# A change to a kernel

A Trainium2 kernel in raw Bass. Each change is traced through the code before it is run; then its result is given, and at the end why.

## The inputs

From the reference program:

~~~python
D_MODEL = 1024
BATCH = 1
SEQ = 512
DEPTH = 1
MIX_WIDTH = D_MODEL
CONV_WIDTH = MIX_WIDTH // 2
CONV_GROUPS = 8
CONV_K = 3
MLSTM_HEADS = 4
MLSTM_V_DIM = (MIX_WIDTH - CONV_WIDTH) // MLSTM_HEADS
MLSTM_QK_DIM = MLSTM_V_DIM // 2
CHUNK = 128
D_FF = 2816
FFN_RESIDUAL_SCALE = 0.5
EPS = 1e-6
NEG_INF = -1e30
IN_SIZES = (CONV_WIDTH, CONV_WIDTH, CONV_WIDTH,
            MLSTM_HEADS * MLSTM_QK_DIM, MLSTM_HEADS * MLSTM_QK_DIM,
            MLSTM_HEADS * MLSTM_V_DIM, MLSTM_HEADS * MLSTM_V_DIM,
            2 * MLSTM_HEADS, 2 * MLSTM_HEADS)
W_IN_COLS = sum(IN_SIZES)
N_HEADS = 16
HEAD_DIM = D_MODEL // N_HEADS
D_ATTN = N_HEADS * HEAD_DIM
BLOCK_Q = 128
SB_SCALE = HEAD_DIM ** -0.5
POOL_WINDOWS = (2, 4, 8, 16)
N_POOL_GROUPS = len(POOL_WINDOWS)
D_POOL = D_MODEL
POOL_GROUP_DIM = D_POOL // N_POOL_GROUPS
SPLITS = (D_ATTN, D_ATTN, D_ATTN, D_ATTN, D_POOL, D_POOL, D_MODEL, D_MODEL)
IN_COLS = sum(SPLITS)
_drawn_inputs = setup_inputs
def setup_inputs(seed=0):
    out = dict(first_inputs(seed))
    for name, value in second_inputs(seed + 1).items():
        if name != "x":
            out[name + "_2"] = value
    return out
def setup_inputs(seed=0):
    import zlib
    import numpy as np
    out = dict(_drawn_inputs(seed))
    spreads = {}
    factors = {'conv_b': 4.475,
     'gate_i_bias': 8.0,
     'mlstm_norm': 3.189,
     'norm_ffn2_post': 3.614,
     'norm_gain_2': 8.0,
     'b_ada_2': 8.0,
     'pool_scale_2': 8.0}
    for name, (base, spread) in spreads.items():
        noise = np.random.default_rng([zlib.crc32(name.encode()), seed]).standard_normal(out[name].shape)
        drawn = base * np.exp(spread * noise) if base else spread * noise
        out[name] = __import__('jax').numpy.asarray(drawn.astype(out[name].dtype))
    for name, factor in factors.items():
        out[name] = (out[name] * factor).astype(out[name].dtype)
    return out
~~~

## The kernel

This version passes the check below. Parts that the changes do not touch are left out, as marked.

~~~python
import concourse.bass as bass
from concourse import mybir
from contextlib import ExitStack
fp32 = mybir.dt.float32
f32r = mybir.dt.float32r
bf16 = mybir.dt.bfloat16
ALU = mybir.AluOpType
ACT = mybir.ActivationFunctionType
AX = mybir.AxisListType
P = 128
T = 512
TB = T // P
D = 1024
KD = D // P
FF = 2816
KF = FF // P
SLOT = 2048
# ... lines 18 to 20 left out
ORDER = [7, 6, 5, 4, 0, 1, 2, 3]
PAIR = [6, 4, 0, 2]
COLS = slice(0, T // 2), slice(T // 2, T)
HEADS = 4
DK = 64
DV = 128
# ... lines 27 to 31 left out
NFO = KF // 2
PLAIN = (2, 2)
SEVEN = tuple(NFO - n for n in PLAIN)
PLAIN_AT, SEVEN_AT = (0, PLAIN[0]), (0, SEVEN[0])
# ... lines 36 to 81 left out
ADA = 3 * D // 4
# ... lines 83 to 91 left out
ATT_DVE = {0: [("Q", 0, 0), ("sum", 1), ("gate",), ("Q", 0, 1), ("lo", 0, 0), ("V",)], 1: [("Q", 0, 2)],
# ... lines 93 to 96 left out
class Chain:
    def __init__(self, engine, sem):
        self.engine, self.sem, self.base, self.n, self.i, self.per = engine, sem, 0, 0, None, 0
    def enter(self, i, per, start=0):
        self.base, self.n, self.i, self.per = self.base + self.n - start * per, 0, i, per
    def leave(self, end):
        assert self.n == self.per, self.n
        self.base, self.n, self.i = self.base + end * self.per, 0, None
    def link(self, instruction):
        self.n += 1
        at = self.base + self.n
        if self.i is not None:
            at = self.i * self.per + at
        instruction.then_inc(self.sem, 1)
        self.engine.wait_ge(self.sem, at)
def program(nc, a, out):
    with ExitStack() as ctx:
# ... lines 114 to 116 left out
        def sem(name):
            return ctx.enter_context(nc.semaphore(name))
        xT = sb("xT", [P, KD, T])
        ah = sb("ah", [P, KD, T], f32r)
        al = sb("al", [P, KD, T], f32r)
        raw = [sb(f"raw{i}", [P, SLOT]) for i in range(2)]
        wh = [sb(f"wh{i}", [P, SLOT], f32r) for i in range(2)]
        wl = [sb(f"wl{i}", [P, SLOT], f32r) for i in range(2)]
        sq = sb("sq", [P, 2, T])
        rstd = sb("rstd", [P, T])
        r4 = sb("r4", [P, TB])
        acc = sb("acc", [P, T])
        scrap = sb("scrap", [P, 4])
        tt = sb("tt", [P, 2, T])
        ident = sb("ident", [P, P])
# ... lines 132 to 134 left out
        identb = sb("identb", [P, P], bf16)
        maskS = sb("maskS", [P, P], bf16)
        zero1 = sb("zero1", [P, 1])
        par_rows = sb("par_rows", [P, P])
        par = sb("par", [P, P])
# ... lines 140 to 162 left out
        with ExitStack() as phase:
            xtok = sb("xtok", [P, TB, D], where=phase)
# ... lines 165 to 233 left out
        sb2, m1, p2, m2, sz = tt, tt, sq, sq, h7
        pvl, v2 = acc, rstd
        ps = ctx.enter_context(nc.psum_tensor("ps", [P, 8, T], fp32))
        raw_full = [sem(f"raw_full{i}") for i in range(2)]
        hi_done, lo_done, hi_front = sem("hi_done"), sem("lo_done"), sem("hi_front")
        raw_first, hi_first, lo_first = sem("raw_first"), sem("hi_first"), sem("lo_first")
        slot_used = sem("slot_used")
# ... lines 241 to 246 stand in the diff
        x_odd = sem("x_odd")
        sq_done, acc_step, sum_done = sem("sq_done"), sem("acc_step"), sem("sum_done")
        var_done, rstd_done, rb_done = sem("var_done"), sem("rstd_done"), sem("rb_done")
        bank_done = sem("bank_done")
        gt_done = sem("gt_done")
        t_done, ah_done, a_ready = sem("t_done"), sem("ah_done"), sem("a_ready")
        silu_done, hid_ready = sem("silu_done"), sem("hid_ready")
# ... lines 254 to 285 left out
        vectors = [("norm_ffn1_pre", 8), ("norm_ffn1_post", 8), ("norm_mix_pre", 8), ("norm_mix_post", 8),
                   ("norm_ffn2_pre", 8), ("norm_ffn2_post", 8), ("norm_gain_2", 8), ("final_gain_2", 8),
                   ("c_2", 8), ("b_ada_2", 24), ("pool_scale_2", 8), ("conv_w", 12), ("conv_b", 4), ("mlstm_norm", 4)]
        col, n_par = {}, 0
# ... lines 290 to 292 left out
        def pcol(name, k):
            return par[:, col[name] + k:col[name] + k + 1]
        def load_vectors(engine, names, loaded):
            for name, rows in names:
                at = col[name]
                engine.dma_start(par_rows[at:at + rows, :], flat(a[name]).rearrange("(r p) -> r p", p=P)).then_inc(loaded, 16)
# ... lines 299 to 314 left out
        R_F1, R_MO, R_F2, R_OUT = 0, NFO, NFO + 4, 2 * NFO + 4
        HALVED = {1: 0, 3: 1}
        BANKS = {0: 0, 1: 15, 2: 30, 3: 37}
        def whole(o, last, j):
# ... lines 319 to 331 stand in the diff
        def span(direction, b):
            return (b * P, T) if direction == 0 else (0, (b + 1) * P)
# ... lines 334 to 347 left out
        def by_pair(ap):
            return ap.rearrange("p (c t) -> p c t", c=2)
# ... lines 350 to 352 left out
            return E[:, h, c // 2, COLS[c % 2]]
        def gained_pair(o, h, q):
# ... lines 355 to 360 stand in the diff
            return al[:, 2 * (j % 2):2 * (j % 2) + 2, :]
        def xg(f, k):
            return hid[:, (10, 4)[f] + k if k < KD // 2 else (10, 8)[f] + k, :]
        def xg_quarter(f, h, half):
            at = ((10, 14), (4, 12))[f][half]
            return hid[:, at:at + 4, COLS[h]]
        def raw_of(f, name):
            tile = raw[(BASE_IN[f] + (name[2] == "1")) % 2]
# ... lines 369 to 377 left out
        def moving_of(name):
            low, high = slice(0, KD // 2), slice(KD // 2, KD)
            if name in ("B11", "T2"):
                return ah[:, low, COLS[name == "T2"]], al[:, low, COLS[name == "T2"]]
            if name in ("B21", "T4"):
                return ah[:, high, COLS[name == "T4"]], al[:, high, COLS[name == "T4"]]
            n = {"T1": 0, "T3": 1, "B22": 2}[name]
            return sh[:, n, :, :], sl[:, n, :, :]
        spare = nc.dram_tensor("spare", (64, T), fp32, kind="Internal").ap()
# ... lines 387 to 395 stand in the diff
            def load_two(n, left, right):
                w = raw[n % 2][:, :].rearrange("p (k c) -> p k c", k=KD)
                sp.dma_start(w[:, :, 0:P], left).then_inc(raw_full[n % 2], 16)
                sp.dma_start(w[:, :, P:2 * P], right).then_inc(raw_full[n % 2], 16)
            def ffn(base_in, w_in, base_out, w_out):
                if base_in:
                    sp.wait_ge(lo_done, base_in - 1)
                    load(base_in, w_in[:, :, 0:CB])
                else:
# ... lines 405 to 410 stand in the diff
                f = 1 if base_in else 0
                with sp.Fori(1, PLAIN[f]) as i:
                    gate, up = sp.snap(i * CB), sp.snap(i * CB + FF)
                    sp.wait_ge(lo_done, i * 2 + (base_in - 1))
                    load(base_in, w_in[:, :, bass.ds(gate, CB)])
                    sp.wait_ge(lo_done, i * 2 + base_in)
                    load(base_in + 1, w_in[:, :, bass.ds(up, CB)])
# ... lines 418 to 480 left out
            with sp.Fori(1, 5) as c:
                at = [sp.snap(c * CB + (c0 - CB)) for c0 in (6 * D, 0, 7 * D, 0)]
                for j, w in enumerate((WHI, WBA, WHI, WBB)):
                    sp.wait_ge(lo_done, c * 4 + (S_FIN + j - 5))
                    load(S_FIN + j, w[:, :, bass.ds(at[j], CB)])
            for j in range(4):
                sp.wait_ge(lo_done, S_OUT + j - 1)
# ... lines 488 to 494 left out
        double = {S_MIX + j for j, s in enumerate(MIXER) if s[1] == "qk"} | set(range(S_ATT, S_POOL + 2))
        landed = {}
        for n in range(S_END):
            landed[n] = landed.get(n - 2, 0) + 16 * (2 if n in double else 1)
        @block.gpsimd
# ... lines 500 to 507 stand in the diff
            for w in range(4):
# ... lines 509 to 517 stand in the diff
                                    pattern=[[-1, P]], channel_multiplier=1)
            nc.gpsimd.affine_select(out=maskS[:], in_=maskS[:], compare_op=ALU.is_ge, fill=NEG, base=-1,
                                    pattern=[[-1, P]], channel_multiplier=1).then_inc(const_done, 1)
            pool.dma_start(gw[:, :, :], WMI[:, :, GO:GO + 16]).then_inc(gates_in, 16)
            pool.wait_ge(par_cols, 1)
            for d in range(2):
# ... lines 524 to 535 stand in the diff
                        c = PAIR[q]
# ... lines 537 to 543 stand in the diff
            for b in range(2):
                ada_load(0, b)
            with pool.Fori(1, 4) as i:
# ... lines 547 to 574 left out
            for j in range(1, KD - 1, 2):
                k = ORDER[j]
                pool.wait_ge(t_done, 8 * T_OF[5] + j + 1)
                nc.gpsimd.tensor_tensor(xT[:, k, :], tt[:, j % 2, :], xT[:, k, :], ALU.add).then_inc(x_odd, 1)
            for h in range(2):
                for q in range(1, 4 - h):
                    pool.wait_ge(sq_done, 8 * 7 + 4 * h + q + 1)
                    if q > 1:
                        pool.wait_ge(acc_step, ACC[7] + 4 * h + q - 1)
                    nc.gpsimd.tensor_tensor(facc[:, h, :], fsq[:, 4 * h, :] if q == 1 else facc[:, h, :], fsq[:, 4 * h + q, :],
                                            ALU.add).then_inc(acc_step, 1)
                if h == 0:
                    pool.wait_ge(acc_step, ACC[7] + 3)
                    nc.gpsimd.tensor_tensor(fold[:, COLS[0]], facc[:, 0, COLS[0]], facc[:, 0, COLS[1]], ALU.add).then_inc(acc_step, 1)
# ... lines 589 to 595 stand in the diff
                if n >= 2:
                    act.wait_ge(slot_used, i * 2 + (n - 1))
                nc.scalar.activation(wh[n % 2][:], raw[n % 2][:], ACT.Copy).then_inc(hi_done, 1)
            def squares(stage, ready, banks=False):
                for j, k in enumerate(ORDER):
                    ready(j, k)
                    if stage == 6:
                        target = sq6(j)
                    elif j >= 2:
                        act.wait_ge(acc_step, ACC[stage] + max(1, j - 2))
                    elif stage:
                        act.wait_ge(*((acc_step, ACC[stage]) if j == 0 else (sum_done, NORM[stage])))
                    if stage != 6:
                        target = sq[:, j % 2, :]
                    source = xT[:, k, :] if not banks else ps[:, k, :] if k < 7 else h7[:]
                    nc.scalar.activation(target, source, ACT.Square).then_inc(sq_done, 1)
            def root(stage, h=None):
                act.wait_ge(var_done, NORM[stage] + (h or 0) + 1)
                part = r4[:] if h is None else r4[:, 2 * h:2 * h + 2]
                nc.scalar.activation(part, part, ACT.Sqrt).then_inc(rstd_done, 1)
            def load_root(n):
                nc.scalar.activation(scrap[:, n:n + 1], zero1[:], ACT.Sqrt)
            def pre_norm(stage, pre, x_stage, shift=False):
                squares(stage, lambda j, k: act.wait_ge(*((x_ready, XB[x_stage] + j // 2 + 1) if j % 2 == 0 else (x_odd, XO[x_stage] + j // 2 + 1))))
                root(stage)
                for j, k in enumerate(ORDER):
                    act.wait_ge(t_done, 8 * T_OF[stage] + j + 1)
                    if shift:
# ... lines 624 to 635 stand in the diff
                    c = PAIR[q]
                    target = by_pair(sq_of(o, h, q))
                    act.wait_ge(*half_whole(o, last, h, 2 * q + 1))
                    if h == 1 and q == 0:
                        nc.scalar.activation(target[:, 0, :], ps[:, 6, COLS[1]], ACT.Square)
                        act.wait_ge(h7_done, o + 1)
                        nc.scalar.activation(target[:, 1, :], h7[:, COLS[0]], ACT.Square).then_inc(sq_done, 1)
                    else:
                        nc.scalar.activation(target, ps[:, c:c + 2, COLS[h]], ACT.Square).then_inc(sq_done, 1)
# ... lines 645 to 685 left out
            def post_norm(stage, o, last):
                def ready(j, k):
# ... lines 688 to 693 left out
            def gained_x(f, k):
                nc.scalar.activation(xg(f, k), xT[:, k, :], ACT.Copy, scale=pcol(("norm_ffn1_pre", "norm_ffn2_pre")[f], k)).then_inc(xg_done, 1)
            def ffn(f, stage, base_in, base_out, first):
                def unit(j, i=0):
                    act.wait_ge(hid_ready, i * 2 + (f * NFO + j + 1))
# ... lines 699 to 701 left out
                        act.wait_ge(p_used, PRODS * last + 3)
                    nc.scalar.activation(rh(j), hid[:, bass.ds(i * 4 + 2 * j, 2), :], ACT.Copy).then_inc(rhi_done, 1)
# ... lines 704 to 716 stand in the diff
                    if name in T_SUMS:
                        act.wait_ge(t_sum, i * 8 + (4 * n + T_SUMS[name]))
                    else:
                        act.wait_ge(raw_block[name], i * 32 + 16 * (n + 1))
                    nc.scalar.activation(ring_of(wh, f, k), weight_of(f, name), ACT.Copy).then_inc(p_hi, 1)
# ... lines 722 to 725 left out
                def pair(i, par, begin=False, end=False):
# ... lines 727 to 734 left out
                    half = slice(0, SLOT // 2), slice(SLOT // 2, SLOT)
# ... lines 736 to 773 left out
                        high(1, i, n + 1)
                plain(0)
# ... lines 776 to 783 stand in the diff
                plain(PLAIN[f] - 1, after=False)
                act.wait_ge(slot_used, base_out - 1)
# ... lines 786 to 789 left out
                with act.Fori(1, (SEVEN[f] - 1) // 2) as i:
# ... lines 791 to 796 left out
                hi(base_out + 1)
                with act.Fori(0, 4) as i:
                    for j in range(2):
                        hi(base_out + j + 2, i)
                        unit(j + 2, i)
                hi(base_out + 10)
# ... lines 803 to 825 stand in the diff
                act.wait_ge(gpad, 1)
                act.wait_ge(gates_in, 16 * 5)
# ... lines 828 to 831 left out
            carry_over(1, S_MIX - 1, "norm_ffn1_post", 1, "norm_mix_pre")
# ... lines 833 to 1049 left out
            def branches(c):
                first, last = (isinstance(c, int) and c == x for x in (0, 3))
# ... lines 1052 to 1110 left out
        def _(dve):
            chain = Chain(dve, dve_self)
            def lo(n, i=0):
                dve.wait_ge(hi_done, i * 2 + (n + 1))
                nc.vector.tensor_tensor(wl[n % 2][:], raw[n % 2][:], wh[n % 2][:].bitcast(fp32), ALU.subtract).then_inc(lo_done, 1)
# ... lines 1116 to 1127 left out
            def variance(stage, bank, spread=True):
                inverse(stage, bank)
                dve.wait_ge(*((rb_done if spread else rstd_done), NORM[stage] + 1))
# ... lines 1131 to 1138 left out
            def pre_norm(stage, pre, gain, between, shift=False):
                inverse(stage, 6)
                between()
                dve.wait_ge(rb_done, NORM[stage] + 1)
                def scaled(j):
                    if j >= 2:
                        dve.wait_ge(a_ready, READY[pre] + j - 1)
                    k = ORDER[j]
                    nc.vector.scalar_tensor_tensor(tt[:, j % 2, :], xT[:, k, :], gain(k), ps[:, 6, :], ALU.mult, ALU.mult).then_inc(t_done, 1)
                scaled(0)
                for j, k in enumerate(ORDER):
                    if j + 1 < KD:
                        scaled(j + 1)
                    dve.wait_ge(ah_done, READY[pre] + j + 1)
                    if shift:
                        nc.vector.scalar_tensor_tensor(al[:, k, :], tt[:, j % 2, :], mod[:, k:k + 1], ah[:, k, :].bitcast(fp32),
# ... lines 1155 to 1165 stand in the diff
                    dve.wait_ge(sq_done, 8 * stage + 4 * h + q + 1)
                    if h or q == 2:
                        dve.wait_ge(*((sum_done, NORM[stage] + 1) if q == 1 else (acc_step, ACC[stage] + 2 * h + 1)))
                    nc.vector.tensor_tensor(acc[:], sq_of(o, h, 0) if q == 1 else acc[:], sq_of(o, h, q), ALU.add).then_inc(acc_step, 1)
                def normed(h, q):
                    n = 4 * h + q
                    if n >= 2:
                        p = n - 2
                        dve.wait_ge(*((x_ready, XB[x_stage] + p // 4 + 1) if p % 4 == 0 else (x_odd, XO[x_stage] + 3 * (p // 4) + p % 4)))
                    dve.wait_ge(ev_done, base + n + 1)
                    dve.wait_ge(*((rb_done, NORM[stage] + h + 1) if q == 0 else (rs_done, 2 * o + h + 1)))
                    spread = ps[:, (7, 5)[h], COLS[0]] if q == 0 else rstd[:, COLS[h]]
# ... lines 1178 to 1240 left out
            def add_squares(stage):
                for j in range(1, 7):
                    dve.wait_ge(sq_done, 8 * stage + j + 1)
                    dve.wait_ge(*((sum_done, NORM[stage]) if j == 1 else (acc_step, ACC[stage] + j - 1)))
                    nc.vector.tensor_tensor(acc[:], sq[:, 0, :] if j == 1 else acc[:], sq[:, j % 2, :], ALU.add).then_inc(acc_step, 1)
# ... lines 1246 to 1270 left out
            def ffn(f, stage, base_in, base_out, first):
# ... lines 1272 to 1278 left out
                def scaled_gate(i):
                    dve.wait_ge(slot_used, i * 2 + (base_in + 1))
                    bank = 6 if isinstance(i, int) and i == 0 else 0
                    nc.vector.tensor_tensor(gt, ps[:, bank:bank + 2, :], r2, ALU.mult).then_inc(gt_done, 1)
                def plain_hidden(i):
                    dve.wait_ge(silu_done, i + (PLAIN_AT[f] + 1))
                    dve.wait_ge(slot_used, i * 2 + (base_in + 2))
# ... lines 1286 to 1303 stand in the diff
                def weight_sum(name, i, n, before=True):
                    if name == "T3" or before:
# ... lines 1306 to 1416 left out
                def modulation(i, b):
                    cols = ada[:, bass.ds(i * ADA, ADA)]
# ... lines 1419 to 1432 left out
                with dve.Fori(0, 4) as i:
                    if not f:
                        chain.enter(i, 6)
                    for j in range(2):
                        lo(base_out + j + 2, i)
# ... lines 1438 to 1440 left out
                if not f:
                    chain.leave(4)
                lo(base_out + 10)
                unit(10)
# ... lines 1445 to 1467 stand in the diff
                    cols = slice(32 * q, 32 * q + HEADS)
                    last = nc.vector.tensor_tensor(gl[:, :, cols], gw[:, :, HEADS * q:HEADS * q + HEADS],
                                                   gh[:, :, cols].bitcast(fp32), ALU.subtract)
# ... lines 1471 to 1476 left out
            def mixer_step(kind, *step):
                if kind == "ada":
# ... lines 1479 to 1481 left out
                    nc.vector.tensor_tensor(gmod[:], gmod[:], par[:, col["norm_gain_2"]:col["norm_gain_2"] + 8], ALU.mult).then_inc(mod_done, 1)
# ... lines 1483 to 1522 left out
                elif kind == "div":
# ... lines 1524 to 1526 left out
                    blocks = ps[:, 6:8, 0:2 * (DV + 1)].rearrange("p w (b d) -> p w b d", d=DV + 1)
                    den, numer = blocks[:, :, :, DV], blocks[:, :, :, 0:DV]
                    each = d4[:].unsqueeze(3).to_broadcast([P, 2, 2, DV])
# ... lines 1530 to 1577 left out
            for n, (p, what, during) in enumerate(MIXER):
# ... lines 1579 to 1585 left out
                sums, r2 = ps[:, b:b + 2, :], rstd[:].unsqueeze(1).to_broadcast([P, 2, T])
# ... lines 1587 to 1638 left out
            def att_step(step, r):
# ... lines 1640 to 1682 left out
                elif kind == "lo":
                    half = step[2]
# ... lines 1685 to 1712 left out
            def att_round(r):
                ends = isinstance(r, int) and r in (0, PAIRS - 1)
                for s in range(16):
                    steps = ATT_DVE.get(s, [])
                    if ends and r == PAIRS - 1 and s == 15:
                        steps = steps[::-1]
# ... lines 1719 to 1839 left out
            dve.wait_ge(rstd_done, NORM[7] + 1)
# ... lines 1841 to 1845 left out
            dve.wait_ge(rstd_done, NORM[7] + 2)
# ... lines 1847 to 1849 left out
        def _(pe):
            def three(bank, w, m, start, stop, shared=False):
# ... lines 1852 to 1868 stand in the diff
                        at = slice(k * CB + c * P, k * CB + (c + 1) * P)
                        last = three(ps[:, banks + c, :], (wh[n % 2][:, at], wl[n % 2][:, at]),
                                     (moving[0][:, k, :], moving[1][:, k, :]), j == 0, j == KD - 1)
                last.then_inc(slot_used, 1)
            def out_slot(n, i, moving, ready, first=False, blocks=range(KD), before=None):
                pe.wait_ge(lo_done, i * 2 + (n + 1))
                pe.wait_ge(rlo_done, ready)
# ... lines 1876 to 1940 left out
            def half_slot(n, h, j, banks):
                k = ORDER[j]
                for c in range(2):
                    at = slice(k * CB + c * P, k * CB + (c + 1) * P)
                    last = three(ps[:, banks + c, COLS[h]], (wh[n % 2][:, at], wl[n % 2][:, at]),
                                 (ah[:, k, COLS[h]], al[:, k, COLS[h]]), j == 0, j == KD - 1)
                if h == 1 and j == KD - 1:
                    last.then_inc(slot_used, 1)
            def keep_busy(bank, n):
                for _ in range(n):
                    nc.tensor.matmul(ps[:, bank, :].rearrange("p (b t) -> p b t", t=P), identb[:],
                                     identb[:].unsqueeze(1).to_broadcast([P, TB, P]), start=True, stop=True)
            def sums(stage, bank):
                for step in range(2):
                    if step == 0:
                        pe.wait_ge(acc_step, ACC[stage] + 6)
                    else:
                        pe.wait_ge(sq_done, 8 * stage + 8)
                    source = acc[:] if step == 0 else sq[:, 1, :]
                    for b in range(TB):
                        last = nc.tensor.matmul(ps[:, bank, b * P:(b + 1) * P], source[:, b * P:(b + 1) * P], ones[:],
                                                start=step == 0 and b == 0, stop=step == 1 and b == TB - 1)
                last.then_inc(sum_done, 1)
            def spread(stage, bank):
                pe.wait_ge(rstd_done, NORM[stage] + 1)
                for b in range(TB):
                    last = nc.tensor.transpose(ps[:, bank, b * P:(b + 1) * P], r4[:, b:b + 1].to_broadcast([P, P]), ident[:])
# ... lines 1968 to 1981 stand in the diff
                        bank = {"T1": BANK5, "B22": BANK5, "B21": BANK2}.get(name, BANK1[par])
                        if name in S_READY:
# ... lines 1984 to 1988 left out
                        elif name == "B11" and begin:
                            pe.wait_ge(gt_done, PLAIN_AT[f] + PLAIN[f])
# ... lines 1991 to 2002 left out
                        last.then_inc(p_used, 1)
                def norm(k):
# ... lines 2005 to 2013 stand in the diff
                    pe.wait_ge(ev_done, 8 * 1 + 5)
                    pe.wait_ge(lo_done, base_in + 1)
                    for h in range(2):
                        for j in range(KD):
                            pe.wait_ge(a_ready, READY[pre] + 8 * h + j + 1)
                            half_slot(base_in, h, j, 6)
# ... lines 2020 to 2022 left out
                        if h == 0:
                            half_spread(3, 5, 1)
                            pe.wait_ge(ev_done, 8 * 1 + 8)
                            pe.wait_ge(hid_ready, PLAIN[0])
                            pe.wait_ge(lo_done, base_in + 2)
                        for j in range(KD):
                            if h:
                                norm(j)
# ... lines 2031 to 2040 stand in the diff
                    products(i, 0)
                    products(i, 1)
# ... lines 2043 to 2046 left out
                def free(c):
                    if c == 2:
                        pe.wait_ge(hid_ready, f * NFO + PLAIN[f])
# ... lines 2050 to 2053 left out
                    elif c == BANK1[1 - SEVEN[f] % 2]:
                        pe.wait_ge(hid_ready, (f + 1) * NFO)
                unit(0, first=True, blocks=[6, 7, 2, 3, BANK1[SEVEN[f] % 2], BANK5, BANK2, BANK1[1 - SEVEN[f] % 2]], before=free)
                with pe.Fori(0, 4) as i:
# ... lines 2058 to 2060 left out
                if f:
                    last_slot(base_out + 10, (rh(0), rl(0)), R_F2 + 11, o, stage + 1,
                              lambda: pe.wait_ge(h7_done, o + 1))
# ... lines 2064 to 2081 stand in the diff
                    pe.wait_ge(wk_free, WORK[step] - 2)
                return ps[:, 4 + WORK[step] % 2, :]
            def mixer_step(kind, *step):
# ... lines 2085 to 2090 left out
                elif kind == "sums":
                    pe.wait_ge(rs_done, 2)
                    pe.wait_ge(acc_step, ACC[2] + 2)
# ... lines 2094 to 2155 left out
            for n, (p, what, during) in list(enumerate(MIXER))[1:]:
# ... lines 2157 to 2160 left out
                def steps(k):
# ... lines 2162 to 2164 left out
            def free(c):
# ... lines 2166 to 2172 left out
            for j in range(3):
                moving = (yh[:, j, :, :], yl[:, j, :, :]) if j < 2 else (ah[:, 0:2, :], al[:, 0:2, :])
# ... lines 2175 to 2230 left out
            def steps_of(j, r):
                def steps(k):
# ... lines 2233 to 2276 left out
            def branches(c):
                first = isinstance(c, int) and c == 0
# ... lines 2279 to 2293 left out
            def free(c):
# ... lines 2295 to 2298 left out
            for j in range(3):
                out_slot(S_OUT + j, 0, (ah[:, 2 * j:2 * j + 2, :], al[:, 2 * j:2 * j + 2, :]), R_OUT + j + 1, first=j == 0,
                         blocks=[4, 5, 6, 7, 0, 1, 2, 3], before=free if j == 0 else None)
# ... lines 2302 to 2322 left out
            base = 8 * T_OF[7]
# ... lines 2324 to 2375 left out
~~~

## The check

Each version is built for the chip and then run in the instruction-level simulator with its race detector on. The run must end, and the outputs must be finite and agree with the reference within bounds. A version can fail by a data race, a semaphore race, a deadlock, NaN or inf, wrong values, a read of memory that it has not written, or a refusal by the build. The simulator fills memory that was never written with NaN and refuses most reads of bytes that still belong to an earlier tile.

## Change 1, to the kernel above

~~~diff
--- before.py
+++ after.py
@@ -241,6 +241,7 @@
         x_in, par_in = [sem(f"x_in{b}") for b in range(TB)], sem("par_in")
         gates_in = sem("gates_in")
         const_done, par_cols, par_ready = sem("const_done"), sem("par_cols"), sem("par_ready")
+        ident_done, gain_in, gain_ready, par_mm = sem("ident_done"), sem("gain_in"), sem("gain_ready"), sem("par_mm")
         xt_mm = sem("xt_mm")
         x_ready = sem("x_ready")
         x_act = sem("x_act")
@@ -319,13 +320,13 @@
             return (bank_done, BANKS[o] + j + 1) if j < 7 else (slot_used, last + 1)
         def half_whole(o, last, h, j):
             return (bank_done, BANKS[o] + 8 * h + j + 1) if 8 * h + j < 15 else (slot_used, last + 1)
-        X_DVE = 5
+        X_DVE = 4
         FIRST, OTHER = slice(SLOT // 2, SLOT), slice(0, SLOT // 2)
         XB = {0: 0, 1: X_DVE, 2: X_DVE + 2, 3: X_DVE + 4, 4: X_DVE + 8}
         XO = {1: 0, 2: 6, 3: 12}
         ACC = {0: 0, 1: 6, 2: 10, 3: 12, 4: 16, 5: 18, 6: 24, 7: 27}
         NORM = {0: 0, 1: 1, 2: 3, 3: 4, 4: 6, 5: 7, 6: 8, 7: 9}
-        READY = {0: 0, 1: 8, 2: 24, 3: 40}
+        READY = {0: 0, 1: 16, 2: 32, 3: 48}
         T_OF = {1: 0, 3: 1, 5: 2, 6: 3, 7: 4}
         OUT_BANKS = ((4, 6), (5, 7))
         OT_ACT, OT_DVE = [1, 4, 5, 6], [2, 3, 7, 8]
@@ -355,6 +356,13 @@
             c = PAIR[q]
             return by_pair(hid[:, 8 + 4 * h + c // 2, :] if o == 0 else E[:, h, c // 2, :])
         BASE_IN = S_F1I, S_F2I
+        X_BANK = (0, 1, 2, 3), (4, 5, 0, 1)
+        X_COPY = {(0, 0): "dve", (0, 1): "dve", (0, 2): "act", (0, 3): "act", (1, 0): "act", (1, 1): "act", (1, 2): "dve", (1, 3): "dve"}
+        def x_turned(h, j):
+            return ps[:, X_BANK[h][j // 2], COLS[ORDER[j] - PAIR[j // 2]]]
+        def x_pair(h, q):
+            c = PAIR[q]
+            return xT[:, c:c + 2, COLS[h]], by_pair(ps[:, X_BANK[h][q], :])
         def rh(j):
             return ah[:, 2 * (j % 2):2 * (j % 2) + 2, :]
         def rl(j):
@@ -387,9 +395,10 @@
         block = ctx.enter_context(nc.Block())
         @block.sync
         def _(sp):
-            for b in range(TB):
+            def x_block(b):
                 sp.dma_start(xtok[:, b, :], a["x"][0, b * P:(b + 1) * P, :]).then_inc(x_in[b], 16)
-            load_vectors(sp, vectors[9:], par_in)
+            for b in range(2):
+                x_block(b)
             def load(n, source):
                 w = raw[n % 2][:, :].rearrange("p (k c) -> p k c", k=source.shape[1])
                 sp.dma_start(w, source).then_inc(raw_full[n % 2], 16)
@@ -405,6 +414,8 @@
                     w = raw[0][:, :].rearrange("p (k c) -> p k c", k=KD)
                     sp.dma_start(w[:, KD // 2:KD, :], w_in[:, KD // 2:KD, 0:CB]).then_inc(raw_first, 16)
                     sp.dma_start(w[:, 0:KD // 2, :], w_in[:, 0:KD // 2, 0:CB]).then_inc(raw_full[0], 16)
+                    for b in range(2, TB):
+                        x_block(b)
                 if base_in:
                     sp.wait_ge(lo_done, base_in)
                 load(base_in + 1, w_in[:, :, FF:FF + CB])
@@ -500,8 +511,10 @@
         def _(pool):
             chain = Chain(pool, pool_self)
             nc.gpsimd.memset(zero1[:], 0.0)
+            chain.link(nc.gpsimd.memset(ident[:], 0.0))
+            nc.gpsimd.affine_select(out=ident[:], in_=ident[:], compare_op=ALU.not_equal, fill=1.0, base=0,
+                                    pattern=[[-1, P]], channel_multiplier=1).then_inc(ident_done, 1)
             nc.gpsimd.memset(ones[:], 1.0)
-            nc.gpsimd.memset(ident[:], 0.0)
             nc.gpsimd.memset(identb[:], 0.0)
             nc.gpsimd.memset(maskF[:], 0.0)
             nc.gpsimd.memset(maskB[:], 0.0)
@@ -509,9 +522,8 @@
                 for t in range(WINDOWS[w]):
                     nc.gpsimd.memset(invc[:, w, t:t + 1], 1.0 / (t + 1))
             chain.link(nc.gpsimd.memset(maskS[:], 0.0))
-            for m in (ident, identb):
-                nc.gpsimd.affine_select(out=m[:], in_=m[:], compare_op=ALU.not_equal, fill=1.0, base=0,
-                                        pattern=[[-1, P]], channel_multiplier=1)
+            nc.gpsimd.affine_select(out=identb[:], in_=identb[:], compare_op=ALU.not_equal, fill=1.0, base=0,
+                                    pattern=[[-1, P]], channel_multiplier=1)
             nc.gpsimd.affine_select(out=maskF[:], in_=maskF[:], compare_op=ALU.is_ge, fill=NEG, base=0,
                                     pattern=[[1, P]], channel_multiplier=-1)
             nc.gpsimd.affine_select(out=maskB[:], in_=maskB[:], compare_op=ALU.is_ge, fill=NEG, base=0,
@@ -524,12 +536,6 @@
                 for at, name in ((32 * d, "gate_i_bias"), (64 + 32 * d, "gate_f_bias")):
                     pool.dma_start(gbias[at:at + HEADS, :],
                                    a[name][0:1, HEADS * d:HEADS * d + HEADS].rearrange("o h -> h o")).then_inc(gates_in, 16)
-            def add_squares(stage):
-                for j in range(1, 7):
-                    pool.wait_ge(sq_done, 8 * stage + j + 1)
-                    if j > 1:
-                        pool.wait_ge(acc_step, ACC[stage] + j - 1)
-                    nc.gpsimd.tensor_tensor(acc[:], sq[:, 0, :] if j == 1 else acc[:], sq[:, j % 2, :], ALU.add).then_inc(acc_step, 1)
             def add_residual(stage):
                 for h in range(2):
                     for q in range(1, 4):
@@ -537,7 +543,6 @@
                         pool.wait_ge(t_done, 8 * T_OF[stage] + 4 * h + q + 1)
                         nc.gpsimd.tensor_tensor(xT[:, c:c + 2, COLS[h]], by_pair(tt[:, q % 2, :]), xT[:, c:c + 2, COLS[h]],
                                                 ALU.add).then_inc(x_odd, 1)
-            add_squares(0)
             def ada_load(i, b):
                 pool.dma_start(ada_raw[:, b, :, :], WAD[:, 4 * b:4 * b + 4, bass.ds(i * ADA, ADA)]).then_inc(ada_in[b], 16)
             pool.wait_ge(p_used, PRODS * SEVEN[0])
@@ -589,7 +594,10 @@
         @block.scalar
         def _(act):
             chain = Chain(act, act_self)
-            load_vectors(act, vectors[:9], par_in)
+            load_vectors(act, vectors[:1], gain_in)
+            act.wait_ge(ident_done, 1)
+            nc.scalar.activation(scrap[:, 0:1], zero1[:], ACT.Copy)
+            load_vectors(act, vectors[1:], par_in)
             def hi(n, i=0):
                 step = landed[n] - landed[n - 2] if n >= 2 else 16
                 act.wait_ge(raw_full[n % 2], i * step + landed[n])
@@ -624,12 +632,13 @@
                         nc.scalar.activation(ah[:, k, :], tt[:, j % 2, :], ACT.Identity, bias=mod[:, k:k + 1]).then_inc(ah_done, 1)
                     else:
                         nc.scalar.activation(ah[:, k, :], tt[:, j % 2, :], ACT.Copy).then_inc(ah_done, 1)
-            def scaled_hi(gain, between=None):
-                for j, k in enumerate(ORDER):
-                    if between and j == 3:
-                        between()
-                    act.wait_ge(x_ready, min(j + 1, X_DVE))
-                    nc.scalar.activation(ah[:, k, :], xT[:, k, :], ACT.Copy, scale=pcol(gain, k)).then_inc(ah_done, 1)
+            def turned_hi(h, j):
+                k = ORDER[j]
+                act.wait_ge(xt_mm, KD * h + j + 1)
+                nc.scalar.activation(ah[:, k, COLS[h]], x_turned(h, j), ACT.Copy, scale=pcol("norm_ffn1_pre", k)).then_inc(ah_done, 1)
+            def x_copy(h, q):
+                assert X_COPY[h, q] == "act"
+                nc.scalar.activation(*x_pair(h, q), ACT.Copy).then_inc(x_act, 1)
             def carry_over(stage, last, gain, x_stage, pre_gain):
                 o, base = HALVED[stage], 8 * HALVED[stage]
                 def squared(h, q):
@@ -704,13 +713,18 @@
                 first_pair = SEVEN_AT[f]
                 last = first_pair + SEVEN[f] - 1
                 def plain(i, after=True):
-                    if after:
+                    initial = isinstance(i, int) and i == 0
+                    if after and (f or not initial):
                         hi(base_in + 2, i)
-                    if isinstance(i, int) and i == 0:
+                    if initial:
                         root(stage)
+                    if initial and not f:
+                        hi(base_in + 3)
+                        for k in range(3, KD):
+                            gained_x(f, k)
                     act.wait_ge(gt_done, i + (PLAIN_AT[f] + 1))
                     nc.scalar.activation(sg, gt, ACT.Silu).then_inc(silu_done, 1)
-                    if after:
+                    if after and (f or not initial):
                         hi(base_in + 3, i)
                 def high(k, i, n):
                     name = PRODUCTS[k]
@@ -776,8 +790,9 @@
                 if PLAIN[f] > 2:
                     with act.Fori(1, PLAIN[f] - 1) as i:
                         plain(i)
-                for k in range(KD):
-                    gained_x(f, k)
+                if f:
+                    for k in range(KD):
+                        gained_x(f, k)
                 moving_sum(sh[:, 0, :, :], "S1")
                 moving_sum(sh[:, 2, :, :], "S4")
                 moving_sum(sh[:, 1, :, :], "S3")
@@ -803,23 +818,37 @@
                 unit(10)
                 first()
                 hi(base_out + 11)
-            act.wait_ge(const_done, 1)
-            nc.scalar.activation(scrap[:, 0:1], zero1[:], ACT.Copy)
-            for j, k in list(enumerate(ORDER))[X_DVE:]:
-                act.wait_ge(xt_mm, j + 1)
-                nc.scalar.activation(xT[:, k, :], ps[:, k, :], ACT.Copy).then_inc(x_act, 1)
+            act.wait_ge(gain_ready, 1)
+            for j in range(2):
+                turned_hi(0, j)
             act.wait_ge(raw_first, 16)
             nc.scalar.activation(wh[0][:, FIRST], raw[0][:, FIRST], ACT.Copy).then_inc(hi_first, 1)
+            for j in range(2, 4):
+                turned_hi(0, j)
+            act.wait_ge(raw_full[0], landed[0])
+            nc.scalar.activation(wh[0][:, OTHER], raw[0][:, OTHER], ACT.Copy).then_inc(hi_done, 1)
+            for j in range(4, KD):
+                turned_hi(0, j)
+            for q in (2, 3):
+                x_copy(0, q)
+            for j in range(KD):
+                turned_hi(1, j)
+            hi(1)
+            for q in (0, 1):
+                x_copy(1, q)
+            def turned(j, k):
+                if j == 0:
+                    act.wait_ge(x_act, 4)
+                    act.wait_ge(x_ready, 2)
+                elif j == 2:
+                    hi(2)
+                elif j == 4:
+                    act.wait_ge(x_ready, X_DVE)
+            squares(0, turned)
             act.wait_ge(par_ready, 1)
-            act.wait_ge(x_act, KD - X_DVE)
-            def other_half():
-                act.wait_ge(raw_full[0], landed[0])
-                nc.scalar.activation(wh[0][:, OTHER], raw[0][:, OTHER], ACT.Copy).then_inc(hi_done, 1)
-            scaled_hi("norm_ffn1_pre", between=other_half)
-            hi(1)
-            squares(0, lambda j, k: None)
+            for k in range(3):
+                gained_x(0, k)
             nc.scalar.activation(sc[:], par[:, col["c_2"]:col["c_2"] + KD], ACT.Silu).then_inc(sc_done, 1)
-            act.wait_ge(const_done, 1)
             load_root(3)
             def gates_hi():
                 load_root(0)
@@ -1155,11 +1184,14 @@
                                                        ALU.add, ALU.subtract).then_inc(a_ready, 1)
                     else:
                         nc.vector.tensor_tensor(al[:, k, :], tt[:, j % 2, :], ah[:, k, :].bitcast(fp32), ALU.subtract).then_inc(a_ready, 1)
-            def scaled_lo(j, gain):
+            def turned_lo(h, j):
                 k = ORDER[j]
-                dve.wait_ge(ah_done, j + 1)
-                nc.vector.scalar_tensor_tensor(al[:, k, :], xT[:, k, :], pcol(gain, k), ah[:, k, :].bitcast(fp32),
+                dve.wait_ge(ah_done, KD * h + j + 1)
+                nc.vector.scalar_tensor_tensor(al[:, k, COLS[h]], x_turned(h, j), pcol("norm_ffn1_pre", k), ah[:, k, COLS[h]].bitcast(fp32),
                                                ALU.mult, ALU.subtract).then_inc(a_ready, 1)
+            def x_copy(h, q):
+                assert X_COPY[h, q] == "dve"
+                nc.vector.tensor_copy(*x_pair(h, q)).then_inc(x_ready, 1)
             def carry_over(stage, last, gain, x_stage, pre, pre_gain, early):
                 o, base = HALVED[stage], 8 * HALVED[stage]
                 def squares_added(h, q):
@@ -1286,18 +1318,16 @@
                     nc.vector.tensor_tensor(hid[:, bass.ds(i * 2, 2), :], sg, ps[:, 2:4, :], ALU.mult).then_inc(hid_ready, 1)
                 def plain(i):
                     initial = isinstance(i, int) and i == 0
-                    if initial and f:
+                    if initial:
                         inverse(stage, 4)
-                    lo(base_in + 2, i)
+                    lo(base_in + (2 if f or not initial else 3), i)
                     if initial:
-                        if f:
-                            dve.wait_ge(rb_done, NORM[stage] + 1)
-                        else:
-                            variance(stage, 4)
+                        dve.wait_ge(rb_done, NORM[stage] + 1)
                         chain.link(nc.vector.tensor_copy(rstd[:], ps[:, 4, :]))
                     scaled_gate(i)
                     plain_hidden(i)
-                    lo(base_in + 3, i)
+                    if f or not initial:
+                        lo(base_in + 3, i)
                 def low(k, i, n):
                     dve.wait_ge(p_hi, i * 2 * PRODS + (PRODS * n + k + 1))
                     nc.vector.tensor_tensor(ring_of(wl, f, k), weight_of(f, PRODUCTS[k]), ring_of(wh, f, k).bitcast(fp32), ALU.subtract).then_inc(p_lo, 1)
@@ -1445,23 +1475,40 @@
                 first()
                 lo(base_out + 11)
             nc.vector.memset(gbias[:], 0.0).then_inc(par_cols, 1)
-            for j, k in enumerate(ORDER[:X_DVE]):
-                dve.wait_ge(xt_mm, j + 1)
-                nc.vector.tensor_copy(xT[:, k, :], ps[:, k, :]).then_inc(x_ready, 1)
-                if j == 1:
-                    dve.wait_ge(xt_mm, KD + 1)
-                    chain.link(nc.vector.tensor_copy(par[:, 0:n_par], ps[:, 7, 0:n_par]))
-                    for name in ("norm_ffn1_post", "norm_ffn2_post"):
-                        cols = par[:, col[name]:col[name] + KD]
-                        last = nc.vector.tensor_scalar(cols, cols, 0.5, None, ALU.mult)
-                    last.then_inc(par_ready, 1)
-            dve.wait_ge(par_ready, 1)
-            for half, ready, done, chunks in ((FIRST, hi_first, lo_first, range(3)), (OTHER, hi_done, lo_done, range(3, KD))):
+            dve.wait_ge(par_mm, 1)
+            nc.vector.tensor_copy(par[:, 0:KD], ps[:, 7, 0:KD]).then_inc(gain_ready, 1)
+            dve.wait_ge(gain_ready, 1)
+            def first_lo(half, ready, done):
                 dve.wait_ge(ready, 1)
                 nc.vector.tensor_tensor(wl[0][:, half], raw[0][:, half], wh[0][:, half].bitcast(fp32), ALU.subtract).then_inc(done, 1)
-                for j in chunks:
-                    scaled_lo(j, "norm_ffn1_pre")
+            for j in range(2):
+                turned_lo(0, j)
+            first_lo(FIRST, hi_first, lo_first)
+            for j in range(2, 4):
+                turned_lo(0, j)
+            first_lo(OTHER, hi_done, lo_done)
+            for j in range(4, KD):
+                turned_lo(0, j)
+            for q in (0, 1):
+                x_copy(0, q)
+            for j in range(KD):
+                turned_lo(1, j)
             lo(1)
+            for q in (2, 3):
+                x_copy(1, q)
+            for j in range(1, 7):
+                if j == 2:
+                    lo(2)
+                dve.wait_ge(sq_done, j + 1)
+                if j > 1:
+                    dve.wait_ge(acc_step, j - 1)
+                nc.vector.tensor_tensor(acc[:], sq[:, 0, :] if j == 1 else acc[:], sq[:, j % 2, :], ALU.add).then_inc(acc_step, 1)
+            dve.wait_ge(par_mm, 2)
+            chain.link(nc.vector.tensor_copy(par[:, KD:n_par], ps[:, 5, KD:n_par]))
+            for name in ("norm_ffn1_post", "norm_ffn2_post"):
+                cols = par[:, col[name]:col[name] + KD]
+                last = nc.vector.tensor_scalar(cols, cols, 0.5, None, ALU.mult)
+            last.then_inc(par_ready, 1)
             def gates_lo():
                 dve.wait_ge(gw_hi, 1)
                 for q in range(4):
@@ -1852,17 +1899,14 @@
                 nc.tensor.matmul(bank, w[0], m[0], start=start, stop=False, skip_group_check=shared)
                 nc.tensor.matmul(bank, w[0], m[1], start=False, stop=False, skip_group_check=shared)
                 return nc.tensor.matmul(bank, w[1], m[0], start=False, stop=stop, skip_group_check=shared)
-            def in_slot(n, i, banks, moving, steps=None, ready=None, each=2, halves=False, free=None):
+            def in_slot(n, i, banks, moving, steps=None, ready=None, each=2, free=None):
                 for j, k in enumerate(ORDER):
                     if steps:
                         steps(j)
-                    if halves and j in (0, 3):
-                        pe.wait_ge((lo_first, lo_done)[j // 3], 1)
                     if j == 0:
                         if free:
                             free()
-                        if not halves:
-                            pe.wait_ge(lo_done, i * each + (n + 1))
+                        pe.wait_ge(lo_done, i * each + (n + 1))
                     if ready is not None:
                         pe.wait_ge(a_ready, READY[ready] + j + 1)
                     for c in range(2):
@@ -1968,14 +2012,39 @@
                 last.then_inc(rb_done, 1)
             def ffn(f, pre, stage, base_in, base_out, o):
                 def plain(i):
-                    first = isinstance(i, int) and i == 0
-                    if not first:
-                        pe.wait_ge(gt_done, i + PLAIN_AT[f])
-                        in_slot(base_in, i, 0, (ah, al))
-                        pe.wait_ge(hid_ready, i + f * NFO)
-                    else:
-                        in_slot(base_in, 0, 6, (ah, al), ready=pre, halves=True)
-                    in_slot(base_in + 1, i, 2, (ah, al), steps=norm if first else None)
+                    pe.wait_ge(gt_done, i + PLAIN_AT[f])
+                    in_slot(base_in, i, 0, (ah, al))
+                    pe.wait_ge(hid_ready, i + f * NFO)
+                    in_slot(base_in + 1, i, 2, (ah, al))
+                def first_pairs():
+                    for h in range(2):
+                        for j in range(KD):
+                            if h == 0 and j in (0, 4):
+                                pe.wait_ge((lo_first, lo_done)[j // 4], 1)
+                            pe.wait_ge(a_ready, KD * h + j + 1)
+                            half_slot(base_in, h, j, 6)
+                            if h == 0 and j == 3:
+                                turn_x(1, range(4))
+                            elif h == 0 and j == KD - 1:
+                                pe.wait_ge(x_ready, 2)
+                                turn_x(1, range(4, KD))
+                    def vectors_and_sums(j):
+                        if j == 0:
+                            pe.wait_ge(x_act, 2)
+                        elif j == 4:
+                            pe.wait_ge(x_act, 4)
+                            pe.wait_ge(par_in, 16 * (len(vectors) - 1))
+                            nc.tensor.transpose(ps[:, 5, 0:n_par], par_rows[0:n_par, :], ident[0:n_par, 0:n_par]).then_inc(par_mm, 1)
+                        elif j == 7:
+                            sums(stage, 4)
+                    in_slot(base_in + 1, 0, 2, (ah, al), steps=vectors_and_sums)
+                    def spread_here(j):
+                        if j == 2:
+                            spread(stage, 4)
+                    pe.wait_ge(x_ready, X_DVE)
+                    in_slot(base_in + 2, 0, 0, (ah, al), steps=spread_here)
+                    pe.wait_ge(hid_ready, 1)
+                    in_slot(base_in + 3, 0, 2, (ah, al))
                 def products(i, par, begin=False):
                     n = SEVEN_AT[f] + par
                     for k, name in enumerate(PRODUCTS):
@@ -2005,9 +2074,7 @@
                     if f and k == 3:
                         pe.wait_ge(acc_step, ACC[4] + 2)
                         next_sums(1, 4)
-                    elif not f and k == 4:
-                        sums(stage, 4)
-                    elif k == (5 if f else 6):
+                    elif k == 5:
                         spread(stage, 4)
                 def pair_halves():
                     pe.wait_ge(rs_done, 2 * 1 + 1)
@@ -2031,10 +2098,10 @@
                             half_slot(base_in + 1, h, j, 2)
                 if f:
                     pair_halves()
+                    with pe.Fori(1, PLAIN[f]) as i:
+                        plain(i)
                 else:
-                    plain(0)
-                with pe.Fori(1, PLAIN[f]) as i:
-                    plain(i)
+                    first_pairs()
                 products(0, 0, begin=True)
                 products(0, 1)
                 with pe.Fori(1, SEVEN[f] // 2) as i:
@@ -2064,18 +2131,22 @@
                     spread(stage + 1, 7)
                 else:
                     last_halves(base_out + 10, (rh(0), rl(0)), R_F1 + 11, o, stage + 1)
+            def turn_x(h, tiles, blocks=range(2)):
+                for b in blocks:
+                    pe.wait_ge(x_in[2 * h + b], 16)
+                    for j in tiles:
+                        k = ORDER[j]
+                        last = nc.tensor.transpose(x_turned(h, j)[:, b * P:(b + 1) * P], xtok[:, 2 * h + b, k * P:(k + 1) * P], ident[:])
+                        if b == 1:
+                            last.then_inc(xt_mm, 1)
+            pe.wait_ge(ident_done, 1)
+            turn_x(0, range(KD), blocks=(0,))
+            pe.wait_ge(gain_in, 16)
+            nc.tensor.transpose(ps[:, 7, 0:KD], par_rows[0:KD, :], ident[0:KD, 0:KD]).then_inc(par_mm, 1)
+            turn_x(0, range(KD), blocks=(1,))
             pe.wait_ge(const_done, 1)
-            for b in range(TB):
-                pe.wait_ge(x_in[b], 16)
-                for k in ORDER:
-                    last = nc.tensor.transpose(ps[:, k, b * P:(b + 1) * P], xtok[:, b, k * P:(k + 1) * P], ident[:])
-                    if b == TB - 1:
-                        last.then_inc(xt_mm, 1)
-            pe.wait_ge(par_in, 16 * len(vectors))
-            pe.wait_ge(x_ready, 1)
-            nc.tensor.transpose(ps[:, 7, 0:n_par], par_rows[0:n_par, :], ident[0:n_par, 0:n_par]).then_inc(xt_mm, 1)
-            pe.wait_ge(x_ready, 2)
-            keep_busy(6, 9)
+            pe.wait_ge(gain_ready, 1)
+            keep_busy(6, 4)
             ffn(0, 0, 0, S_F1I, S_F1O, 0)
             def use_work(*step):
                 if WORK[step] > 2:
~~~

### Trace

1. The diff, hunk by hunk.
- Semaphores `ident_done, gain_in, gain_ready, par_mm` are new.
- `X_DVE` goes from 5 to 4. `READY` becomes 0/16/32/48.
- New helpers `X_BANK`, `x_turned`, `x_pair` use banks 0-3 for token half 0 and banks 4, 5, 0, 1 for half 1.
- SP issues x blocks 0 and 1, both halves of weight slot 0, x blocks 2 and 3, then slot 1. The vectors move to ACT.
- Pool builds `ident` first and loses `add_squares(0)`.
- ACT scales `ah` straight from PSUM by halves and copies four `xT` pairs. It runs `hi(2)` inside the squares, and `hi(3)` and the `gained_x` calls earlier.
- DVE does `turned_lo`, four pair copies, the additions into `acc`, and the copy of `par` in two parts.
- PE gets `turn_x` and `first_pairs`, which replace the first `plain` trips for f=0.

2. Tile addressing. With `ORDER=[7,6,5,4,0,1,2,3]` and `PAIR=[6,4,0,2]`, `ORDER[j]-PAIR[j//2]` gives 1,0,1,0,0,1,0,1. So j=0 (k=7) sits in columns 256-511 of its bank and j=1 (k=6) in 0-255. `x_pair` reads the bank as `(c t)` with c=0 for k=6, which agrees. Output and input are both [P,2,256].

3. Constants and vectors. Pool sets `zero1`, links the `ident` memset, and runs the select that raises `ident_done`. PE waits for that before any transpose. `ones` and `identb` are first read after PE's `const_done` wait. The vector list has 14 entries: one on `gain_in`, 13 on `par_in`, and the wait is `16 * (len(vectors) - 1)`, so it needs all 13. Rows 0-7 are `norm_ffn1_pre`, first in the list; the code assigning `col` is left out. The second part fills 8 to 124. ACT reads `c_2` only after `par_ready`.

4. `xt_mm`. `turn_x(0, ..., blocks=(1,))` raises it to 8 in j order. Half 1 raises it to 12, then 16. `turned_hi` waits `KD*h+j+1`: 1, 9 and 16 at h/j = 0/0, 1/0 and 1/7, each after both blocks of its tile. `turned_lo` waits the same number on `ah_done`, so the transpose is ordered for DVE too.

5. PSUM reuse.
- Tiles 4-7 of half 1 overwrite banks 0 and 1 after `pe.wait_ge(x_ready, 2)`. DVE reaches 2 after all half-0 `turned_lo` and `x_copy(0,0)`, `x_copy(0,1)`. ACT's reads precede them through `ah_done`.
- Banks 2 and 3 go to slot 1 after `x_act` 2, meaning the copies (0,2) and (0,3). DVE's reads are covered by `a_ready`.
- Bank 5 takes the vectors and bank 4 the sums after `x_act` 4, covering copies (1,0) and (1,1).
- Slot 2 enters banks 0 and 1 after `x_ready` 4.
- Bank 7 holds the gain until `gain_ready`; the half slots then use 6 and 7. The h=1 start clears the bank's bits, but h=0 has already ended there and no later h=0 addition is made. Every reuse closes.

6. Could the first slot stall? FIRST holds k=4..7, which are j=0..3, and PE waits `lo_first` at j=0 and `lo_done` at j=4. DVE does tiles 0 and 1, FIRST, tiles 2 and 3, OTHER, tiles 4-7; ACT keeps the same order. PE turns half-1 tiles 0-3 after j=3, so ACT's wait for 9 is served. The wait for `x_ready` 2 needs only half-0 work. No cycle.

7. Slots 2 and 3. SP's single trip waits `lo_done` 1 and 2. ACT's `hi(2)` waits `slot_used` 1, raised by the last half slot before PE reaches its sums. DVE's `lo(2)` waits `hi_done` 3; `hi(2)` comes before square 2, while DVE's preceding addition needs only squares 0 and 1. `hi(3)` waits `slot_used` 2, after slot 1. PE's slot 2 needs `lo_done` 3, then `rstd_done` at j=2; root needs `var_done`, which DVE raises before it waits in `lo(3)`. No cycle. `hi_done` and `lo_done` both end at 4.

8. Squares. Square 2 waits `acc_step` 1, square 4 waits 2, square 7 waits 5: each is the addition that read the `sq` half being overwritten. DVE's sixth addition (j=6) gives `acc_step` 6, which `sums` awaits with `sq_done` 8. Input `xT`: j=0 waits `x_act` 4 and `x_ready` 2, enough for k=4..7 in both halves; j=4 waits `x_ready` 4, enough for k=0..3.

9. Counts carried on. `ah_done` and `a_ready` both grow from 8 to 16 in the first stage, and each `READY` entry after 0 rises by 8. `x_ready` ends at 4, and `XB` starts at `X_DVE`=4. The additions still make 6 steps, so `ACC` stands. `xg_done` gets 3+5=8.

10. `gained_x` writes `hid[10..17]` earlier. If `hid` overlays `xtok`, the transposes are finished: ACT has passed `xt_mm` 16. The `ffn` products come later in PE order. PE's dropped `gt_done` wait on the second trip is harmless, since the first gate is read from bank 6 while slot 2 writes banks 0 and 1. `hid_ready` 1 still guards banks 2 and 3.

11. Is there a bank conflict? Tiles j=0 and j=1 share bank 0. After `xt_mm` 1 ACT may read columns 256-511 while PE transposes j=1 into columns 128-255, and DVE may read j=0 while ACT reads j=1. The bytes are disjoint, so no value is at stake in a byte-level comparison, but the Trainium skill's PSUM page calls any two engines in one bank × quadrant a collision, even two readers. Nothing orders these accesses. Whether the check applies that rule by bank is the open point. The last visible `ev_done` wait before the unchanged `half_spread(3, 5, 1)`, which writes bank 5, is 8+5, while the visible wait for the rest, 8+8, comes later. That suggests unordered disjoint columns of a bank are tolerated, though `half_spread`'s own waits are left out, so it does not prove it.

12. Weighing. Counts, reuse of bytes and queue orders all close. The riskiest new access is the rewrite of banks 0 and 1 by half 1, closed by `pe.wait_ge(x_ready, 2)`. The remaining risk is the shared bank of step 11, a finding of type B if banks are compared whole. The forecast is a pass, with that reservation.

Verdict before the run: it passes the check (chance of passing: 73 in 100).

### Result

The version failed with a data race.

~~~text
PsumBankConflict: PSUM bank conflict (core 0): Activation READ(ps) and the earlier PE WRITE(ps) both use PSUM bank 0, partitions 0-31, and nothing orders them: the earlier instruction is PE instruction #11 and engine Activation is only synchronized with PE instructions through #10.
Prior Instruction I-4616 :  PE Matmult out=[dt.float32@ps_set+128:[[4096, 128], [1, 128]]] in=[dt.float32@ident_set:[[128, 128], [1, 128]], dt.float32@xtok_set+1792:[[4096, 128], [1, 128]]] start_tensor_calc=True stop_tensor_calc=True is_transpose=True tile_size=(128, 128) tile_position=(0, 0)  update:S[xt_mm]++1
Current Instruction I-589 : ACT Activation wait:S[xt_mm]>=1 out=[dt.float32r@ah_set+3584:[[4096, 128], [1, 256]]] in=[dt.float32@ps_set+256:[[4096, 128], [1, 256]], 0, dt.float32@par_set+7:[[128, 128], [1, 1]], 0] func=ActivationFunctionType.Copy  update:S[ah_done]++1
~~~

## Trying a fix

Step 11 found this: ACT I-589 reads k=7 in bank 0 after `xt_mm` 1, with PE #11 (I-4616) unordered. Each bank must finish transposing before ACT, finish ACT before DVE, and finish DVE before ACT's copies; consumer waits supply this without moving tiles.

~~~diff
--- before.py
+++ after.py
@@ -635,8 +635,9 @@
             def turned_hi(h, j):
                 k = ORDER[j]
-                act.wait_ge(xt_mm, KD * h + j + 1)
+                act.wait_ge(xt_mm, KD * h + 2 * (j // 2) + 2)
                 nc.scalar.activation(ah[:, k, COLS[h]], x_turned(h, j), ACT.Copy, scale=pcol("norm_ffn1_pre", k)).then_inc(ah_done, 1)
             def x_copy(h, q):
                 assert X_COPY[h, q] == "act"
+                act.wait_ge(a_ready, KD * h + 2 * q + 2)
                 nc.scalar.activation(*x_pair(h, q), ACT.Copy).then_inc(x_act, 1)
             def carry_over(stage, last, gain, x_stage, pre_gain):
@@ -1187,5 +1188,5 @@
             def turned_lo(h, j):
                 k = ORDER[j]
-                dve.wait_ge(ah_done, KD * h + j + 1)
+                dve.wait_ge(ah_done, KD * h + 2 * (j // 2) + 2)
                 nc.vector.scalar_tensor_tensor(al[:, k, COLS[h]], x_turned(h, j), pcol("norm_ffn1_pre", k), ah[:, k, COLS[h]].bitcast(fp32),
                                                ALU.mult, ALU.subtract).then_inc(a_ready, 1)
~~~

Both tiles of a bank now finish each phase before the next engine enters, including the read-read cases. Counts stay unchanged. DVE's later `ah_done` target is reached before ACT needs DVE. ACT's copies need 6, 8, 10 and 12 on `a_ready`, all supplied before DVE depends on those copies. The main remaining risk is a fault in the left-out code that this conflict hid. Chance of passing: 82 in 100.

The patched version passed the check.

The pass confirms that the three sets of waits together clear the reported conflict and cause no deadlock; no chip ran the patched version. They cure the fault. The overlap of PE with ACT, and of ACT with DVE, on the two tiles of one bank is given up; the layout and the reads straight from PSUM stay. No run tested a hunk alone, so the pass does not show that the check requires the waits between ACT's and DVE's reads.

## Why change 1 failed

The race check compares bank and partitions, as the message's wording shows, so disjoint columns do not excuse an unordered pair. Before the change each k had its own bank, read after that bank's last transpose. The Trainium skill's PSUM page says such an overlap of a TensorE write and a ScalarE read raises `PSUM_COLLISION`, with wrong read data. A chip would be harmed whenever the two overlap, which is likely here; not run.

The trace in hindsight. Step 11 found the pair and the bank rule, and wrote "Nothing orders these accesses". It went wrong in calling the check's rule "the open point": the check fails a version for a data race, and two unordered accesses that the skill page calls a collision should have been counted as one. Its support was an analogy with `half_spread(3, 5, 1)`, which it admitted proved nothing. Step 12 turned that into a forecast of a pass, and wrongly named the rewrite of banks 0 and 1, which `x_ready` 2 orders, as the riskiest new access; the riskiest was the unordered sharing of a bank.

Steps 4 and 5 followed bytes only. Step 4's "each after both blocks of its tile" holds but omits the partner tile in the bank; setting `xt_mm` 1 against the next transpose shows the gap. Step 5's "Every reuse closes" holds for overwriting, not for two engines in one bank at once. The same pattern stood in banks 1, 2 and 3 of half 0 at `xt_mm` 3, 5 and 7, in banks 4, 5, 0 and 1 of half 1 at 9, 11, 13 and 15, and between ACT and DVE. The patched version orders those pairs too. The other counts recheck: 124 columns, 16 `a_ready`, `hi_done` and `lo_done` at 4.

To carry over. When a change packs two tiles into one PSUM bank on the same 32-partition quadrants, check that every two accesses there by different engines are ordered one way or the other, reads against reads included, even where their bytes are disjoint.
